# A change to a kernel

A Trainium2 kernel in raw Bass. Each change is traced through the code before it is run; then its result is given, and at the end why.

## The inputs

From the reference program:

~~~python
D_MODEL = 1024
BATCH = 1
SEQ = 256
DEPTH = 2
GRID_W = 64
CTX_LEN = 256
N_MOD = 6
EPS = 1e-6
D_CONV = D_MODEL // 2
CONV_WIDTH = 31
D_POOL = D_MODEL // 2
POOL_WINDOWS = (2, 4, 8, 16)
POOL_GROUP = D_POOL // len(POOL_WINDOWS)
EVEN_IN = 2 * D_CONV + D_POOL
EVEN_MIX = D_CONV + D_POOL
MLA_HEADS = 4
Q_LORA = D_MODEL // 4
KV_LORA = D_MODEL // 8
QK_NOPE = 128
QK_ROPE = 64
V_HEAD = 128
DIFF_HEADS = 4
DIFF_QK = 64
DIFF_V = 128
DIFF_QK_COLS = DIFF_HEADS * 2 * DIFF_QK
Q_COLS = Q_LORA + DIFF_QK_COLS
KV_COLS = KV_LORA + QK_ROPE + DIFF_QK_COLS + DIFF_HEADS * DIFF_V
ODD_IN = Q_COLS + KV_COLS
ODD_MIX = MLA_HEADS * V_HEAD + DIFF_HEADS * DIFF_V
MLA_SCALE = (QK_NOPE + QK_ROPE) ** -0.5
DIFF_SCALE = DIFF_QK ** -0.5
ROPE_BASE = 10000.0
Q_BLOCK = 128
N_EXPERTS = 32
N_GROUPS = 8
EXPERTS_PER_GROUP = N_EXPERTS // N_GROUPS
TOP_K = 2
D_EXPERT = 256
N_EVEN = (DEPTH + 1) // 2
N_ODD = DEPTH // 2
kernel_name = "hybrid_conv_pool_mla_diffattn_moe_dit"
~~~

The reference program's inputs, by name, type and shape:

~~~text
x: float32 [1, 256, 1024]
c: float32 [1, 1024]
ctx: float32 [1, 256, 1024]
c_ctx: float32 [1024]
mod_w: float32 [2, 1024, 6144]
mod_b: float32 [2, 6144]
norm_g: float32 [2, 2, 1024]
even_w_in: float32 [1, 1024, 1536]
conv_dw_w: float32 [1, 31, 512]
conv_dw_b: float32 [1, 512]
conv_ln_g: float32 [1, 512]
conv_ln_b: float32 [1, 512]
pool_w: float32 [1, 4, 128, 128]
pool_scale: float32 [1, 512]
even_w_out: float32 [1, 1024, 1024]
odd_w_in: float32 [1, 1024, 1984]
mla_g_cq: float32 [1, 256]
mla_w_uq: float32 [1, 256, 768]
mla_g_ckv: float32 [1, 128]
mla_w_ukv: float32 [1, 128, 1024]
qk_g_mla: float32 [1, 2, 192]
qk_g_diff: float32 [1, 2, 64]
diff_lambda: float32 [1, 4, 64]
diff_sub_g: float32 [1, 128]
odd_w_out: float32 [1, 1024, 1024]
router_w: float32 [1024, 32]
router_b: float32 [32]
moe_w_gate: float32 [2, 32, 1024, 256]
moe_w_up: float32 [2, 32, 1024, 256]
moe_w_down: float32 [2, 32, 256, 1024]
~~~

## The kernel

This version passes the check below. Parts that the changes do not touch are left out, as marked.

~~~python
from contextlib import ExitStack
import math
import numpy as np
import concourse.bass as bass
from concourse import mybir
P = 128
D = 1024
KC = D // P
NT = 4
HALF = 256
TOK = 512
N_MOD = 6
# ... lines 13 to 21 left out
ST = 64
# ... lines 23 to 49 left out
def constants():
# ... lines 51 to 73 left out
    row, col = (t // 64).astype(np.float32), (t % 64).astype(np.float32)
# ... lines 75 to 81 left out
R_TAPS = 128
# ... lines 83 to 104 left out
    for kind in OIN:
# ... lines 106 to 139 left out
        at = free.pop(0)
# ... lines 141 to 151 left out
def generator_kernel(nc, a, out):
    STREAM = stream_plan()
    where = {u: n for n, u in enumerate(STREAM)}
    PLACES = slot_plan(STREAM)
    with ExitStack() as ctx:
# ... lines 157 to 159 left out
        def sem(name):
            if name not in sems:
                sems[name] = ctx.enter_context(nc.semaphore(name))
            return sems[name]
# ... lines 164 to 167 left out
        csg = sb("csg", [P, 16])
        mods = sb("mods", [P, 2, N_MOD, KC, 2])
        gsc = sb("gsc", [P, 2, 2, KC, 2])
        rw = sb("rw", [P, KC, EXPERTS])
        X = sb("X", [P, NT, D])
# ... lines 173 to 175 left out
        GB = sb("GB", [P, 2, D])
        pw = GB[:, :, :].rearrange("p a d -> p (a d)")[:, 1088:1600].rearrange("p (g d) -> p g d", g=4)
        MR = sb("MR", [P, 2, 512])
        rows = MR[:, 0, 0:384].rearrange("p (b d) -> p b d", b=3)
        WORK = sb("WORK", [P, 8576])
# ... lines 181 to 186 stand in the diff
            s, e = CONST[name]
            return cst[:, s + lo:(e if hi is None else s + hi)]
        ident = C("ident")
        used = [0]
        def cut(n):
            used[0] += n
            return small[:, used[0] - n:used[0]]
        ss = cut(4)
        rstd = cut(4)
        XS = {"a": B[:, :].rearrange("p (i d) -> p i d", i=NT), "m": WORK[:, 0:4096].rearrange("p (i d) -> p i d", i=NT)}
# ... lines 197 to 261 left out
        PBANK = (0, 1, 4, 5)
# ... lines 263 to 279 left out
        ROW_GATES = [GB[:, 1, 0:512], GB[:, 1, 512:1024], MR[:, 0, :], MR[:, 1, :]]
# ... lines 281 to 289 left out
        last_tok = csg[:, 0:2]
        SPREAD = [(t, h) for t in range(NT) for h in (0, 1)]
# ... lines 292 to 294 left out
        PP = wk[:, 2288:2288 + 2176].rearrange("p (g s t) -> p g s t", g=4, s=2)
        CV = wk[:, 4464:4464 + 2048].rearrange("p (m t) -> p m t", m=4)
        ACC = [wk[:, 6512 + 512 * i:7024 + 512 * i] for i in (0, 1)]
        SGL = [wk[:, 7536 + 512 * i:8048 + 512 * i] for i in (0, 1)]
# ... lines 299 to 306 stand in the diff
                self.eng, self.s, self.n = eng, sem(name), 0
            def __call__(self, ins):
                self.n += 1
                ins.then_inc(self.s, 1)
# ... lines 311 to 314 left out
        SUMS = [[MR[:, h, :] for h in (0, 1)], [B[:, 2048 + 512 * h:2560 + 512 * h] for h in (0, 1)],
                [B[:, 3072 + 512 * h:3584 + 512 * h] for h in (0, 1)], [wk[:, 512 * h:512 * h + 512] for h in (0, 1)]]
        SUM_STEPS = {6: 2, 7: 1, 8: 3, 9: 1, 11: 9, 13: 9, 14: 5}
        def freed(n):
# ... lines 319 to 323 left out
            if u[0] == "win":
                return ("glu_mm", 4 * u[1] + 4) if u[1] < 2 else ("pool_mm", 4)
            if u[0] == "wout":
                return "out_mm", 8 * u[1] + (u[2] + 1) * (4, 2)[u[1]]
            if u[0] == "oin":
                return "proj_mm", 1 + max(i for i, it in enumerate(ITEMS) if it[0] == u[1])
# ... lines 330 to 353 left out
        ssq = cut(16)
        rs = cut(16)
        ssr = cut(4)
        mx = cut(4)
        nb = cut(4)
        es = cut(4)
        ri = cut(16)
        oss = cut(2)
# ... lines 362 to 368 stand in the diff
        def count(i, kinds):
            return sum(it[0] in kinds for it in ITEMS[:i])
        OUT_BANKS = ((4, 5, 6), (0, 1))
        NORMED = ("kd", "ckv", "ql", "qd", "qm", "kvm")
        BLOCKS = {"kd": 4, "qd": 4, "ckv": 1, "ql": 2, "qm": 3, "kvm": 3}
        def project_pe(pe, loaded, sum_columns):
            def source(i):
# ... lines 376 to 380 left out
                dst = bank[PBANK[i % 4]]
                if kind in OIN:
# ... lines 383 to 387 left out
                    for k in range(KC):
                        mm = pe.matmul(dst[:, 0:hi - lo], hT[:, k, t * P:(t + 1) * P], w[:, k, :], start=k == 0, stop=k == KC - 1)
                else:
                    n = where[("lora",)]
                    lora = pieces(n)[0]
                    if kind == "kvm" and t == 0 and p == 0:
                        loaded(pe, n)
                        pe.wait_ge(sem("cols"), sum(it[0] in ("ckv", "ql") for it in ITEMS))
                    if kind == "qm":
                        for k in range(2):
                            mm = pe.matmul(dst[:, 0:384], cqT[:, k, (t - 2) * P:(t - 1) * P],
                                           lora[:, 768 * k + 384 * p:768 * k + 384 * p + 384], start=k == 0, stop=k == 1)
                    else:
                        mm = pe.matmul(dst[:, :], ckvT[:, t * P:(t + 1) * P], lora[:, 1536 + 512 * p:2048 + 512 * p],
                                       start=True, stop=True)
                mm.then_inc(sem("proj_mm"), 1)
            def turn(i):
# ... lines 405 to 408 left out
                if c >= 2:
                    pe.wait_ge(sem("cols"), c - 1)
# ... lines 411 to 428 left out
        def attention_pe(pe, sum_rows):
            pe.wait_ge(sem("cols"), count(99, NORMED))
# ... lines 431 to 473 left out
            def turn_o(i):
# ... lines 475 to 477 left out
                pe.transpose(bank[6][:, 0:P], OR[i % 2], ident).then_inc(sem("o_turned"), 1)
# ... lines 479 to 490 left out
        def attention_scalar(act, gate_rows):
            def cols(i):
# ... lines 493 to 515 left out
                ins.then_inc(sem("cols"), 1)
# ... lines 517 to 550 left out
            def o_cols(i):
# ... lines 552 to 556 left out
                else:
                    act.wait_ge(sem("pv_mm"), i + 1)
                    act.activation(to, bank[VBANK[i % 2]][:, 0:P], ACT.Copy).then_inc(sem("o_cols"), 1)
# ... lines 560 to 566 left out
            def turned_probs(i):
# ... lines 568 to 570 left out
                act.activation(PT[i % 2], bank[4][:, :], ACT.Copy).then_inc(sem("pt_done"), 1)
# ... lines 572 to 582 left out
            gate_rows("a1", (1,), (2, 3))
        def moe_scalar(act, L, gate_rows, hcols, experts):
            nt, c, over, ntile = moe_plan(L)
            score = routing(L)["score"]
            if L == 0:
                act.wait_ge(sem("logit_parts"), 2)
                act.activation(MR[:, 0, 0:HALF], bank[0][:, 0:HALF], ACT.Copy).then_inc(sem("logit_rows"), 1)
            act.wait_ge(sem("logit_parts"), (3, 5)[L])
            act.activation(MR[:, 0, nt * P - HALF:nt * P], bank[1][:, 0:HALF], ACT.Copy).then_inc(sem("logit_rows"), 1)
# ... lines 592 to 594 left out
            act.wait_ge(sem("raw_scaled"), L + 1)
            act.activation(score[:, 32 * (nt - 2):32 * nt], score[:, 32 * (nt - 2):32 * nt], ACT.Sigmoid).then_inc(sem("scored"), 1)
            H2 = h2_order(nt)
            def h_rows(part):
                for n in part:
                    t, h = H2[n]
                    act.wait_ge(sem("h2_turned"), 8 * L + n + 1)
                    act.activation(B[:, 1024 * t + 512 * h:1024 * t + 512 * h + 512], bank[2 * (n % 2)][:, :], ACT.Copy).then_inc(sem("h2_rows"), 1)
            if L == 0:
                hcols("m0", 1, range(4), LAST_BANKS)
# ... lines 605 to 613 stand in the diff
                    act.activation(hw[:, 2048:3072].rearrange("p (s k j) -> p k s j", s=2, k=KC)[:, 4 * h:4 * h + 4],
                                   bank[7 - 7 * h][:, :].rearrange("p (k s j) -> p k s j", k=4, s=2), ACT.Copy).then_inc(sem("first_cols"), 1)
                else:
                    for k in range(4):
                        ins = act.activation(HG[1][0][:, 4 * h + k, :], bank[7 - 7 * h][:, ST * k:ST * k + ST], ACT.Identity,
                                             bias=mods[:, 1, 3, 4 * h + k, 1:2], scale=gsc[:, 1, 1, 4 * h + k, 1:2])
                    ins.then_inc(sem("first_cols"), 1)
            if L == 0:
                gate_rows(0, (3, 4))
# ... lines 623 to 645 left out
        def overflow_scalar(act, L):
            n = overflow_count(act, L)
            with act.If(n > 0):
                with act.Fori(0, n) as j:
                    for q in range(2):
# ... lines 651 to 653 left out
                        act.activation(HET[0].rearrange("p f s -> p (f s)"), bank[3][:, 0:DE], ACT.Copy).then_inc(sem(f"over_het{L}"), 1)
# ... lines 655 to 698 left out
        def overflow_vector(dve, L):
            c = moe_plan(L)[1]
            n = overflow_count(dve, L)
            with dve.If(n > 0):
# ... lines 703 to 705 left out
                with dve.Fori(0, n) as j:
# ... lines 707 to 709 left out
                    if L == 0:
                        g0, gd, s0, sd = ROW_GATES
                        mk = msk[:, bass.ds(j + 8 * c, 1)]
                        dve.scalar_tensor_tensor(out=OXS, in0=gd, scalar=mk, in1=g0, op0=ALU.mult, op1=ALU.add).then_inc(sem("over_t10"), 1)
# ... lines 714 to 724 left out
                    else:
                        dve.tensor_tensor(by_half(HG[1][0]), turned_halves(), by_half(gsc[:, 1, 1, :, 1:2].to_broadcast([P, KC, ST])), ALU.mult).then_inc(sem("over_t11"), 1)
                        dve.wait_ge(sem("over_t11"), 4 * j + 1)
                        dve.tensor_tensor(HG[1][0], HG[1][0], mods[:, 1, 3, :, 1:2].to_broadcast([P, KC, ST]), ALU.add).then_inc(sem("over_hg1"), 1)
# ... lines 729 to 748 left out
        def take_old(pool, L, dst, i):
            rows_ = moe_plan(L)[0] * P
            return pool.indirect_dma_start(dst, None, xa.rearrange(HALVES, h=2), bass.IndirectOffsetOnAxis(ap=smalli[:, i:i + 1], axis=0),
                                           bounds_check=2 * rows_ - 1, oob_is_err=False)
        def put_new(pool, L, src, i):
            rows_ = moe_plan(L)[0] * P
            dst = (xa, out[0])[L].rearrange(HALVES, h=2)
            return pool.indirect_dma_start(dst, bass.IndirectOffsetOnAxis(ap=smalli[:, i:i + 1], axis=0), src, None,
# ... lines 757 to 781 left out
                    pool.wait_ge(sem(f"over_stored{L}"), 16 * j + 16)
            with pool.Else():
                pool.nop()
            pool.nop()
# ... lines 786 to 792 stand in the diff
        LAST_BANKS = (4, 6, 7, 1)
        shifted = MR[:, 1, 256:256 + EXPERTS]
        shift_rows = MR[0:2, 1, 288:288 + EXPERTS]
        rws = MR[:, 1, 0:KC * EXPERTS].rearrange("p (k e) -> p k e", k=KC)
        RAWT = [B[:, 2048 + 1024 * j:3072 + 1024 * j] for j in (0, 1)]
        def x_tiles(tag):
            return (2, 3) if tag == "m1" else (0, 1, 2, 3)
        def norm_of(tag):
            return int(tag[1]), int(tag[0] == "m"), 3 * int(tag[0] == "m")
        def stream_cols(tag):
            return [(1, 0, 256)] if tag == "m1" else [(0, 0, 256), (1, 256, 512)]
        @block.sync
        def _(sp):
            def load(n, pairs):
# ... lines 807 to 831 left out
                if STREAM[n][0] == "gu" and STREAM[n][2] >= EXPERTS - 2:
                    (dst, src), = pairs
                    sp.dma_start(dst[:, 0:2048], src[:, 0:2048]).then_inc(sem(f"weights_in{at}"), 16)
                    if STREAM[n][2] == EXPERTS - 1:
                        for i in (n - 1, n):
                            (dst, src), = expert_sources(STREAM[i][1], STREAM[i][2], i, "gu")
                            sp.dma_start(dst[:, 2048:4096], src[:, 2048:4096]).then_inc(sem("last_halves"), 16)
                    return
                if STREAM[n][0] == "down" and STREAM[n][2] == STEPS - 1:
                    (dst, src), = pairs
                    sp.dma_start(dst[:, 0:2048], src[:, 0:2048]).then_inc(sem(f"weights_in{at}"), 16)
                    sp.dma_start(dst[:, 2048:4096], src[:, 2048:4096]).then_inc(sem("last_down"), 16)
                    return
                for dst, src in pairs:
                    sp.dma_start(dst, src).then_inc(sem(f"weights_in{at}"), 16)
            def save_rows(L):
                sp.wait_ge(sem("x_added"), (8, 20)[L])
                for j, t in enumerate(x_tiles(f"m{L}")):
                    sp.dma_start(xa[j * P:(j + 1) * P, :], X[:, t, :]).then_inc(sem("x_saved"), 16)
            sp.dma_start(rows[96:128, 0, :], a["norm_g"].rearrange("i n (c p) -> (i n c) p", p=P)).then_inc(sem("rows_in"), 16)
            sp.dma_start(rows[0:96, 0, :], a["mod_b"].rearrange("i (v p) -> (i v) p", p=P)).then_inc(sem("rows_in"), 16)
            sp.dma_start(rows[0:124, 1, :], a["conv_dw_w"][0].rearrange("t (c p) -> (t c) p", p=P)).then_inc(sem("rows_in"), 16)
# ... lines 854 to 867 left out
        def _(pe):
            pe.wait_ge(sem("rows_in"), 16 * 14)
# ... lines 870 to 872 left out
            pe.transpose(bank[7][:, 256:294], rows[0:NROWS3, 2, :], ident[0:NROWS3, 0:NROWS3]).then_inc(sem("par_turned"), 1)
# ... lines 874 to 910 left out
            def sum_rows():
                pe.wait_ge(sem("sum_done"), 4 * TAPS + 2 * KC)
                pe.wait_ge(sem("exp_done"), len(UNITS))
                for h in range(2):
                    pe.matmul(bank[2 + h][:, :], C("ones").to_broadcast([P, P]), SUMS[0][h], start=True, stop=True).then_inc(sem("gate_mms"), 1)
            def sum_moe_rows():
                pe.wait_ge(sem("sum_done"), 4 * TAPS + 8 * KC)
                pe.wait_ge(sem("gate_rows"), gates_before("a1") + 1)
                for h in range(2):
                    mm = pe.matmul(bank[2][ST * h:ST * h + ST, :], C("ones").to_broadcast([P, ST]), SUMS[3][h], start=True, stop=True)
                mm.then_inc(sem("gate_mms"), 1)
# ... lines 922 to 945 left out
            def turn_raw(L, j):
                pe.wait_ge(sem("x_added"), (7, 19)[L] + j)
                for h in range(2):
                    if j == 1 and h == 1:
                        pe.wait_ge(sem("logit_rows"), (1, 4)[L])
                    for k in range(4):
                        mm = pe.transpose(bank[RAW_BANKS[j][h]][:, k * P:(k + 1) * P], X[:, 2 + j, 512 * h + k * P:512 * h + (k + 1) * P], ident)
                    mm.then_inc(sem("raw_turned"), 1)
            def shift_row(L):
                for k in range(KC):
                    mm = pe.matmul(bank[7][0:2, 0:EXPERTS], mods[:, L, 3, k, :], rw[:, k, :], start=k == 0, stop=k == KC - 1)
                mm.then_inc(sem("logit_parts"), 1)
            def turn_last(tag, ks):
                at = 4 * (tag == "m0")
                pe.wait_ge(sem("xs"), 4 * nth(tag) + 2 + at // 2)
                for k in ks:
                    if k >= 4:
                        pe.wait_ge(sem("ht_0"), ht_before(tag, 0) + at + k - 3)
                    for j in range(2):
                        mm = pe.transpose(bank[LAST_BANKS[k % 4]][:, j * P:(j + 1) * P], XS["m"][:, 2 + j, k * P:(k + 1) * P], ident)
                    mm.then_inc(sem("turned"), 1)
            def gates(tag, L, v, streams, banks):
                n = 0
                for s in streams:
                    for h in range(2):
                        for c in range(4):
                            mm = pe.matmul(bank[banks[n]][:, c * P:(c + 1) * P],
                                           mods[:, L, v, 4 * h + c, s:s + 1].to_broadcast([P, P]), ident, start=True, stop=True)
                        mm.then_inc(sem("gate_mms"), 1)
                        n += 1
            def moe_gates(banks):
                for n, col in enumerate((mods[:, 0, 5, :, 0:1], gdiff.unsqueeze(2))):
                    for c in range(4):
                        for h in range(2):
                            k = 4 * h + c
# ... lines 981 to 995 stand in the diff
                    w = slot(n)
                    loaded(pe, n)
                    for j, t in enumerate(tiles):
# ... lines 999 to 1006 left out
            def route(L):
# ... lines 1008 to 1012 left out
                def turn_logits(n, b, tiles):
                    pe.wait_ge(sem("logit_rows"), n)
                    for j, t in enumerate(tiles):
                        mm = pe.matmul(bank[b][:, j * 32:j * 32 + 32], MR[:, 0, t * P:(t + 1) * P], C("sel32"), start=True, stop=True)
                    mm.then_inc(sem("logits"), 1)
                if L == 0:
                    for i in range(2):
                        pe.wait_ge(sem(f"ht_{i}"), ht_before("m0", i) + 4)
# ... lines 1021 to 1023 left out
                pe.matmul(bank[4][:, 0:EXPERTS], ident[0:2, 1:2].to_broadcast([2, P]), shift_rows, start=True, stop=True)
# ... lines 1025 to 1031 left out
                def h_rows(part):
                    for n in part:
# ... lines 1034 to 1040 left out
                        for k in range(4):
                            mm = pe.transpose(bank[2 * (n % 2)][:, k * P:(k + 1) * P], hT[:, 4 * h + k, t * P:(t + 1) * P], ident)
                        mm.then_inc(sem("h2_turned"), 1)
                if L == 0:
                    turn_last("m0", range(4))
                    h_rows(range(2))
                    turn_last("m0", range(4, KC))
# ... lines 1048 to 1051 left out
                pe.matmul(bank[5][:, 0:n8], C("lower"), G[:, 0:n8], start=True, stop=False)
                for s in range(nt):
                    mm = pe.matmul(bank[5][:, 8 * s + 8:n8].rearrange("p (b g) -> p b g", g=8), C("ones").to_broadcast([P, P]),
                                   G[:, 8 * s:8 * s + 8].unsqueeze(1).to_broadcast([P, nt - s, 8]), start=False, stop=s == nt - 1)
# ... lines 1056 to 1062 stand in the diff
                for h in range(2):
                    if L == 0:
                        pe.wait_ge(sem("h2_rows"), 6 + 2 * h)
                    for k in range(4):
# ... lines 1067 to 1080 left out
            def experts(L):
                c = moe_plan(L)[1]
                G0, U0 = GROUPS * L, STEPS * L
                def turn_rows(g, s):
# ... lines 1085 to 1094 left out
                    for i in range(4):
                        mm = pe.transpose(bank[0][:, i * P:(i + 1) * P], XSG[L][s][:, i * P:(i + 1) * P], ident)
                    mm.then_inc(sem(f"hg_turned_{s}"), 1)
                def gate_up(u, s, middle=None):
# ... lines 1099 to 1110 left out
                    dst = bank[7] if s else bank[1 + u % 2]
# ... lines 1112 to 1121 left out
                def turn_hidden(u, s):
                    if u == 0 and s == 0:
                        pe.wait_ge(sem("gate_rows"), gates_before(f"m{L}") + (2, 1)[L])
# ... lines 1125 to 1208 left out
            def pool_rows(g):
# ... lines 1210 to 1216 left out
                mm.then_inc(sem("pool_mm"), 1)
# ... lines 1218 to 1238 left out
            gates("a0", 0, 2, (0, 1), (0, 1, 2, 3))
# ... lines 1240 to 1242 left out
            for g in range(4):
                pe.wait_ge(sem("pooled"), g + 1)
                pe.matmul(bank[4 + g][:, :], pw[:, g, :], mixT[:, g, :], start=True, stop=True).then_inc(sem("pool_mm"), 1)
            def out_half(i, ks):
                h, j = divmod(i, NT)
# ... lines 1248 to 1257 left out
            pe.wait_ge(sem("gate_rows"), 4)
            for t in range(NT):
                for m in range(4):
                    mm = pe.transpose(bank[t][:, m * P:(m + 1) * P], CV[:, m, t * P:(t + 1) * P], ident)
# ... lines 1262 to 1265 left out
            for m in range(4):
                for t in range(NT):
                    mm = pe.transpose(bank[m][:, t * P:(t + 1) * P], LNS[:, t, m * P:(m + 1) * P], ident)
                mm.then_inc(sem("ln_turned"), 1)
            mod_turn(6)
            for i in range(8):
# ... lines 1272 to 1282 stand in the diff
            turn_pair("m0", 0, range(4, KC))
            turn_raw(0, 0)
            turn_raw(0, 1)
            for i in range(2):
                pe.wait_ge(sem(f"ht_{i}"), ht_before("m0", i) + 4)
# ... lines 1288 to 1291 left out
            turn_pair("a1", 0, range(4))
            mod(7)
            turn_pair("a1", 0, range(4, KC))
            turn_pair("a1", 1, range(KC))
            for i in range(2):
                pe.wait_ge(sem(f"ht_{i}"), ht_before("a1", i) + 8)
# ... lines 1298 to 1309 left out
        def _(act):
            r1 = "(o p) -> o p"
            for r, n, src in ((R_CCTX, 8, a["c_ctx"].rearrange(r1, p=P)), (R_C, 8, a["c"][0].rearrange(r1, p=P)),
# ... lines 1313 to 1316 left out
                act.dma_start(rows[r - 256:r - 256 + n, 2, :], src).then_inc(sem("rows_in"), 16)
            act.wait_ge(sem("par_ready"), 1)
            act.activation(csg[:, :], par[:, R_CCTX:R_CCTX + 16], ACT.Sigmoid).then_inc(sem("sig_done"), 1)
            def square_rows(tag, order):
                if tag == "a0":
                    act.wait_ge(sem("x_in"), 64)
                for j in order:
                    t = x_tiles(tag)[j]
                    if tag[0] == "m":
                        act.wait_ge(sem("x_added"), 16 * norm_of(tag)[0] + len(x_tiles(tag)) + j + 1)
                    if tag == "a1":
                        act.wait_ge(sem("x_added"), 8 + 2 * t + 2)
                    act.activation(XS[tag[0]][:, t, :], X[:, t, :], ACT.Square,
                                   accum_out=ss[:, t:t + 1]).then_inc(sem("ss"), 1)
            def mod_copy(i):
                act.wait_ge(sem("mod_mm"), i + 1)
                act.activation(MR[:, i % 2, :], bank[MOD_BANK[i]][:, :], ACT.Copy).then_inc(sem("mod_rows"), 1)
# ... lines 1334 to 1340 left out
            def hcols(tag, i, ks=range(0, KC, 2), banks=(0, 1, 2, 3)):
                L, n, v = norm_of(tag)
                act.wait_ge(sem("gsc"), 2 * L + n + 1)
                s, lo, hi = stream_cols(tag)[i]
                for k in ks:
                    u = KC * i + k
                    act.wait_ge(sem("turned"), 16 * nth(tag) + u + 1)
                    if tag == "m0" and u == 6:
                        act.wait_ge(sem("x_added"), 7)
                    act.activation(hT[:, k, lo:hi], bank[banks[u % 4]][:, 0:HALF], ACT.Identity,
                                   bias=mods[:, L, v, k, s:s + 1], scale=gsc[:, L, n, k, s:s + 1]).then_inc(sem("ht_0"), 1)
            def shift_row(L):
                act.wait_ge(sem("logit_parts"), (1, 4)[L])
                act.activation(shift_rows, bank[7][0:2, 0:EXPERTS], ACT.Copy).then_inc(sem("logit_rows"), 1)
            def raw_cols(L, j, h):
                act.wait_ge(sem("raw_turned"), 4 * L + 2 * j + h + 1)
                act.activation(RAWT[j][:, 512 * h:512 * h + 512], bank[RAW_BANKS[j][h]][:, :], ACT.Copy).then_inc(sem("raw_cols_0"), 1)
            def gate_rows(tag, streams, banks):
                n = 0
                for s in streams:
                    for h in range(2):
                        act.wait_ge(sem("gate_mms"), gates_before(tag) + n + 1)
                        act.activation(GB[:, s, 512 * h:512 * h + 512], bank[banks[n]][:, :], ACT.Copy)\
                           .then_inc(sem("gate_rows"), 1)
                        n += 1
            def moe_gate_rows(L, banks):
                for n, b in enumerate(banks):
                    act.wait_ge(sem("gate_mms"), gates_before(f"m{L}") + n + 1)
                    act.activation(GM[n], bank[b][:, :], ACT.Copy).then_inc(sem("gate_rows"), 1)
            def experts(L):
# ... lines 1371 to 1376 left out
                def hidden_cols(u, s):
                    act.wait_ge(sem(f"he_turned_{s}"), U0 + u + 1)
                    act.activation(HET[s].rearrange("p f s -> p (f s)"), bank[3 + s][:, 0:DE], ACT.Copy).then_inc(sem(f"het_{s}"), 1)
# ... lines 1380 to 1414 left out
            for u in range(0, 2 * KC, 2):
                i, k = divmod(u, KC)
                act.wait_ge(sem("turned"), u + 1)
                act.activation(hT[:, k, 256 * i:256 * i + 256], bank[u % 4][:, 0:HALF], ACT.Copy).then_inc(sem("ht_0"), 1)
            mod_copy(1)
            act.wait_ge(sem("gsc"), 1)
            act.wait_ge(sem("ht_0"), 8)
            for k in range(0, KC, 2):
                for s, lo, hi in stream_cols("a0"):
                    act.activation(hT[:, k, lo:hi], hT[:, k, lo:hi], ACT.Identity,
                                   bias=mods[:, 0, 0, k, s:s + 1], scale=gsc[:, 0, 0, k, s:s + 1]).then_inc(sem("ht_0"), 1)
# ... lines 1426 to 1430 left out
            def pool_in(g):
                act.wait_ge(sem("pool_mm"), g + 1)
                act.activation(PP[:, g, :, PADP:PADP + HALF], bank[4 + g % 2][:, :].rearrange("p (s t) -> p s t", s=2), ACT.Copy)\
# ... lines 1434 to 1442 left out
            act.wait_ge(sem("pads"), 2)
# ... lines 1444 to 1452 left out
            for g in range(4):
                act.wait_ge(sem("pool_mm"), 4 + g + 1)
                act.activation(mixT[:, 4 + g, :], bank[4 + g][:, :], ACT.Identity, scale=par[:, R_PSC + g:R_PSC + g + 1])\
                   .then_inc(sem("pool_out"), 1)
            gate_rows("a0", (0, 1), (0, 1, 2, 3))
            mod_copy(6)
            for m in range(4):
                act.wait_ge(sem("ln_turned"), NT + m + 1)
                if m >= 2:
                    act.wait_ge(sem("mix_done"), m - 1)
# ... lines 1463 to 1468 stand in the diff
            hcols("m0", 0, (4, 6))
            raw_cols(0, 0, 0)
            raw_cols(0, 0, 1)
            raw_cols(0, 1, 0)
            square_rows("m0", (3,))
            moe_scalar(act, 0, moe_gate_rows, hcols, experts)
            square_rows("a1", range(4))
            mod_copy(7)
            hcols("a1", 0)
            hcols("a1", 1)
            attention_scalar(act, gate_rows)
            moe_gate_rows(1, (2,))
            square_rows("m1", (0,))
# ... lines 1482 to 1486 left out
            square_rows("m1", (1,))
            moe_scalar(act, 1, moe_gate_rows, hcols, experts)
        def attention_vector(dve, link, mod_sum, sum_columns):
            tt, ts, red = dve.tensor_tensor, dve.tensor_scalar, dve.tensor_reduce
            la = brow[:, B_LAM:B_LAM + 256].rearrange("p (a b d) -> p a b d", a=2, b=2)
            dve.wait_ge(sem("brow_in"), 64)
            dve.wait_ge(sem("ht_1"), ht_before("a1", 1) + 8)
# ... lines 1494 to 1496 left out
            def rope(rows_, n, t, out_):
                r4 = rows_.rearrange("p (n a d) -> p n a d", n=n, a=2)
                cosb = C("cos", 32 * (t - 2), 32 * (t - 1)).unsqueeze(1).to_broadcast([P, 2 * n, 32])
                sinb = C("sin", 32 * (t - 2), 32 * (t - 1)).unsqueeze(1).to_broadcast([P, 2 * n, 32])
# ... lines 1501 to 1507 left out
                tt(o4[:, :, 0, :], c4[:, :, 0, :], s4[:, :, 1, :], ALU.subtract)
# ... lines 1509 to 1523 left out
            def rows_of(i):
# ... lines 1525 to 1538 left out
                if kind == "kvm":
                    two = src[:, :].rearrange("p (h d) -> p h d", h=2)[:, :, 0:P]
                    tt(qn[:, 0:256].rearrange("p (h d) -> p h d", h=2), two, rb_, ALU.mult).then_inc(sem("item_dve"), 1)
                    tt(rt.rearrange("p (h d) -> p h d", h=2), KR[:, t, :].unsqueeze(1).to_broadcast([P, 2, 64]),
                       r.unsqueeze(2).to_broadcast([P, 2, 64]), ALU.mult).then_inc(sem("rows_done"), 1)
# ... lines 1544 to 1623 left out
        def _(dve):
# ... lines 1625 to 1628 left out
            dve.memset(YP[:, :, :, PADC + HALF:], 0.0).then_inc(sem("pads"), 1)
            dve.memset(PP[:, :, :, 0:PADP], 0.0)
            dve.memset(PP[:, :, :, PADP + HALF:], 0.0).then_inc(sem("pads"), 1)
            dve.wait_ge(sem("pads"), 2)
# ... lines 1633 to 1637 left out
            tt(cs[:, :, 0:2].rearrange("p k s -> p s k"), csg.rearrange("p (s k) -> p s k", s=2),
               par[:, R_CCTX:R_CCTX + 16].rearrange("p (s k) -> p s k", s=2), ALU.mult).then_inc(sem("par_ready"), 1)
            def mod_columns(i):
                L, v = MOD_PAIRS[i]
                r = R_MODB + 48 * L + 8 * v
                dve.wait_ge(sem("mod_turned"), i + 1)
                tt(mods[:, L, v, :, :].rearrange("p (h c) s -> p h c s", h=2), bank[7][:, 0:16].rearrange("p (c h s) -> p h c s", c=4, h=2),
                   par[:, r:r + 8].rearrange("p (h c) -> p h c", h=2).unsqueeze(3).to_broadcast([P, 2, 4, 2]), ALU.add).then_inc(sem("mod_cols"), 1)
            def mod_sum(n):
# ... lines 1647 to 1653 stand in the diff
                    dve.wait_ge(sem("sum_done"), 4 * TAPS + n - 1)
                w, c, acc = columns(unit, 1024 * (k % 4) + 512 * h, 512), cs[:, k, 1:2], SUMS[j][h]
                if k == 0 and j in (1, 2):
                    ins = ts(acc, w, c, None, ALU.mult)
# ... lines 1658 to 1660 left out
            def sum_columns(j, n):
                r = R_MODB + 48 + 8 * (j + 2)
                dve.wait_ge(sem("mod_turned"), 7 + j + n)
                tt(mods[:, 1, j + 2:j + 2 + n, :, :].rearrange("p v k s -> p (v k) s"),
                   bank[7][:, 16 * j:16 * (j + n)].rearrange("p (k s) -> p k s", s=2),
                   par[:, r:r + 8 * n].unsqueeze(2).to_broadcast([P, 8 * n, 2]), ALU.add).then_inc(sem("mod_cols"), 1)
            def norm_scale(L, n):
                dve.wait_ge(sem("mod_cols"), (2, 5, 8, 9)[2 * L + n])
                g = par[:, R_NORM + 16 * L + 8 * n:R_NORM + 16 * L + 8 * n + 8]
                for s in range(2):
                    ins = dve.scalar_tensor_tensor(out=gsc[:, L, n, :, s], in0=mods[:, L, 3 * n + 1, :, s], scalar=1.0, in1=g, op0=ALU.add, op1=ALU.mult)
                ins.then_inc(sem("gsc"), 1)
# ... lines 1673 to 1676 left out
            def norm_rows(tag):
                L, n, v = norm_of(tag)
                if tag == "a1":
# ... lines 1680 to 1685 left out
            def hcols(tag, i, ks):
                L, n, v = norm_of(tag)
                dve.wait_ge(sem("gsc"), 2 * L + n + 1)
                s, lo, hi = stream_cols(tag)[i]
                for k in ks:
                    u = KC * i + k
                    dve.wait_ge(sem("turned"), 16 * nth(tag) + u + 1)
                    ts(hT[:, k, lo:hi], bank[u % 4][:, 0:HALF], gsc[:, L, n, k, s:s + 1], mods[:, L, v, k, s:s + 1],
                       ALU.mult, ALU.add).then_inc(sem("ht_1"), 1)
            def raw_weights(L):
                dve.wait_ge(sem("gsc"), 2 * L + 2)
                dve.wait_ge(sem("pool_w_in"), 32)
                dve.wait_ge(sem("gate_mms"), gates_before(f"a{L}") + (4, 2)[L])
                tt(rws, rw[:, :, :], gsc[:, L, 1, :, 1:2].to_broadcast([P, KC, EXPERTS]), ALU.mult)
            def raw_logits(L):
# ... lines 1701 to 1709 left out
                else:
                    dve.wait_ge(sem("rstd"), 4 * nth("m1") + 2)
# ... lines 1712 to 1716 left out
                ins.then_inc(sem("raw_scaled"), 1)
            def add_out(L, streams):
                nj = 2 * len(streams)
                dve.wait_ge(sem("gate_rows"), gates_before(f"a{L}") + 2 * len(streams))
                for h in range(2):
                    for j in range(nj):
                        i = h * nj + j
                        last = i == 2 * nj - 1
                        if i >= 2:
                            dve.wait_ge(sem("x_added"), 16 * L + i - 1 + last)
# ... lines 1727 to 1731 left out
                        if last:
                            x = X[:, NT - 1, 512:1024]
                            dve.wait_ge(sem("out_used"), 8 * L + i + 1)
                            tt(x, x, OUTT[L][i % 2], ALU.add).then_inc(sem("x_added"), 1)
# ... lines 1736 to 1739 left out
            def route(L):
                nt, c, over, ntile = moe_plan(L)
                r = routing(L)
                dve.wait_ge(sem("brow_in"), 64)
# ... lines 1744 to 1749 left out
                m1, m2, m3 = (r["m12"][:, nt * 8 * i:nt * 8 * i + nt * 8] for i in range(3))
# ... lines 1751 to 1834 left out
                tt(brhs[:, 0:nv * nt * ntile].rearrange("p (t v n) -> p t v n", t=nt, v=nv), mask.unsqueeze(2).to_broadcast([P, nt, nv, ntile]),
                   vals.unsqueeze(3).to_broadcast([P, nt, nv, ntile]), ALU.mult).then_inc(sem("onehot"), 1)
# ... lines 1837 to 1854 left out
            def experts(L):
                c = moe_plan(L)[1]
                G0, U0 = GROUPS * L, STEPS * L
                def rows_in(g):
                    name, before = ROWS_IN[g % 3]
                    dve.wait_ge(sem(name), (32 * (g // 3) + 32, before + 16 * (g // 3) + 16)[L])
                def scaled_rows(g, s):
# ... lines 1862 to 1868 left out
                    g0, gd, s0, sd = ROW_GATES
# ... lines 1870 to 1873 left out
                def group_cols(g, s):
                    dve.wait_ge(sem(f"hg_turned_{s}"), turned_by(L, g))
                    if L == 1:
                        link(tt(by_half(HG[1][0]), turned_halves(), by_half(gsc[:, 1, 1, :, 1:2].to_broadcast([P, KC, ST])), ALU.mult))
                        tt(HG[1][0], HG[1][0], mods[:, 1, 3, :, 1:2].to_broadcast([P, KC, ST]), ALU.add).then_inc(sem("hg_0"), 1)
# ... lines 1879 to 1888 left out
                def out_rows(g, s):
# ... lines 1890 to 1901 left out
                    rows_in(g)
                    dve.tensor_tensor(YO[s], YO[s], XR[L][g % 3][s], ALU.add).then_inc(sem(f"y_rows_{s}"), 1)
                def last_places():
                    for i in range(2):
                        dve.wait_ge(sem(f"hg_turned_{i}"), GROUPS - 1)
                    for i in range(2):
                        for t in range(NT):
                            ins = ts(LAST_HOT[i][:, t * P:t * P + P], C("iota128"), last_tok[:, i:i + 1], float(NOROW - t * P), ALU.subtract, ALU.is_equal)
# ... lines 1910 to 1912 left out
                        out_rows(g, 1)
                    with dve.Else():
                        bump(dve, [("vector_chain", 1), ("y_used_1", 1)] + [("y_rows_1", 1)] * (g < GROUPS - 1))
                    dve.nop()
# ... lines 1917 to 1922 stand in the diff
                    hidden(u, 0)
                    if q == 0 and g:
                        out_rows(g - 1, 0)
                        if c == 2:
# ... lines 1927 to 1952 left out
            for j in range(4):
                scaled("a0", j)
# ... lines 1955 to 1961 left out
            dve.wait_ge(sem("gsc"), 1)
            dve.wait_ge(sem("ht_1"), 8)
            for k in range(1, KC, 2):
                for s, lo, hi in stream_cols("a0"):
                    ts(hT[:, k, lo:hi], hT[:, k, lo:hi], gsc[:, 0, 0, k, s:s + 1], mods[:, 0, 0, k, s:s + 1],
                       ALU.mult, ALU.add).then_inc(sem("ht_1"), 1)
            for m in range(4):
# ... lines 1969 to 1973 left out
                for j in range(TAPS):
                    col = R_TAPS + 4 * j + m
                    src, w, acc = YP[:, m, :, j:j + HALF], par[:, col:col + 1], s3(ACC[j % 2])
# ... lines 1977 to 1988 left out
            for t in range(NT):
                dve.wait_ge(sem("ln_turned"), t + 1)
                link(dve.bn_stats(stats[:, 6 * t:6 * t + 6], bank[t][:, :]))
                dve.bn_aggr(mv[:, 2 * t:2 * t + 2], stats[:, 6 * t:6 * t + 6]).then_inc(sem("ln_stats"), 1)
            dve.wait_ge(sem("ln_rstd"), 1)
            for t in range(NT):
                ts(LNS[:, t, :], bank[t][:, :], mv[:, 2 * t:2 * t + 1], lrs[:, t:t + 1], ALU.subtract, ALU.mult).then_inc(sem("ln_rows"), 1)
            dve.wait_ge(sem("mod_cols"), 6)
            tt(gdiff, mods[:, 0, 5, :, 1], mods[:, 0, 5, :, 0], ALU.subtract)
            for m in range(4):
                dve.wait_ge(sem("sig_done"), m + 6)
                tt(mixT[:, m, :], mixT[:, m, :], SGL[m % 2], ALU.mult).then_inc(sem("mix_done"), 1)
# ... lines 2001 to 2008 stand in the diff
            raw_logits(0)
            route(0)
            experts(0)
            overflow_vector(dve, 0)
            for n, (t, h) in enumerate(SPREAD):
                dve.wait_ge(sem("ln_turned"), 2 * NT + n + 1)
                dve.wait_ge(sem(("x_in", "x_back")[t // 2]), (96, 32)[t // 2])
                x = X[:, t, 512 * h:512 * h + 512]
                tt(x, x, bank[SPREAD_BANKS[n]][:, :], ALU.add).then_inc(sem("x_added"), 1)
            norm_rows("a1")
# ... lines 2019 to 2027 left out
        def _(pool):
            link = Chain(pool, "pool_chain")
            pool.dma_start(cst[:, :], a["const"][:, 0:NCONST - 4 * HALF]).then_inc(sem("const_in"), 16)
            def power(dst, src, n, scale, name):
                link(pool.tensor_scalar(dst, src, scale, EPS, ALU.mult, ALU.add))
                pool.tensor_tensor(dst, dst, C("half", 0, 1).to_broadcast([P, n]), ALU.pow).then_inc(sem(name), 1)
# ... lines 2034 to 2040 left out
            def add_out(L, tiles):
                for h in range(2):
                    for j, t in enumerate(tiles):
                        i = h * len(tiles) + j
                        if i < 2 * len(tiles) - 1:
                            pool.wait_ge(sem("out_used"), 8 * L + i + 1)
                            x = X[:, t, 512 * h:512 * h + 512]
                            pool.tensor_tensor(x, x, OUTT[L][i % 2], ALU.add).then_inc(sem("x_added"), 1)
                        if h == 1:
# ... lines 2050 to 2055 stand in the diff
                        pool.wait_ge(sem(f"y_rows_{s}"), (GROUPS - 1) * L + g + 1)
                        put_new(pool, L, YO[s], 48 + g * c + s).then_inc(sem(f"y_stored_{s}"), 16)
                def take_group(g):
                    for s in range(c):
# ... lines 2060 to 2075 left out
            rstd_of("a0")
# ... lines 2077 to 2081 left out
            for at, src in ((B_RB, a["router_b"]), (B_QKM, a["qk_g_mla"][0].rearrange("a d -> (a d)")),
                            (B_QKD, a["qk_g_diff"][0].rearrange("a d -> (a d)")), (B_LAM, a["diff_lambda"][0].rearrange("a d -> (a d)"))):
                n = src.shape[0]
                pool.dma_start(brow[:, at:at + n], src.partition_broadcast(P)).then_inc(sem("brow_in"), 16)
            pool.wait_ge(sem("const_in"), 32)
            for g, w in enumerate(WINDOWS):
# ... lines 2088 to 2091 left out
                while k < w:
                    width -= k
                    dst = TA if src is not TA else TB
                    link(pool.tensor_tensor(dst[:, :, 0:width], src[:, :, 0:width], src[:, :, k:k + width], ALU.add))
                    src, k = dst, 2 * k
                dst = TA if src is not TA else TB
# ... lines 2098 to 2100 left out
                pool.tensor_tensor(s3, dst[:, :, 0:HALF], PP[:, g, :, PADP:PADP + HALF], ALU.subtract).then_inc(sem("pooled"), 1)
            pool.wait_ge(sem("ln_stats"), NT)
# ... lines 2103 to 2109 left out
            pool.dma_start(MR[0:1, :, :].rearrange("p a d -> p (a d)"), a["mod_b"][1:2, 2 * D:3 * D]).then_inc(sem("brow_in"), 16)
# ... lines 2111 to 2121 left out
            pool.dma_start(wk[0:1, 0:1024], a["mod_b"][1:2, 5 * D:6 * D]).then_inc(sem("brow_in"), 16)
# ... lines 2123 to 2131 left out
def packed(inputs):
    def cols(w, pieces):
# ... lines 2134 to 2164 left out
~~~

## The check

Each version is built for the chip and then run in the instruction-level simulator with its race detector on. The run must end, and the outputs must be finite and agree with the reference within bounds. A version can fail by a data race, a semaphore race, a deadlock, NaN or inf, wrong values, a read of memory that it has not written, or a refusal by the build. The simulator fills memory that was never written with NaN and refuses most reads of bytes that still belong to an earlier tile.

## Change 1, to the kernel above

~~~diff
--- before.py
+++ after.py
@@ -181,6 +181,7 @@
         small = sb("small", [P, 860])
         smalli = sb("smalli", [P, 72], U32)
         bank = [ctx.enter_context(nc.psum_tensor(f"bank{i}", [P, 512], F32)) for i in range(8)]
+        gd = nc.dram_tensor("gate_rows", (32, P), F32, kind="Internal").ap()
         xa = nc.dram_tensor("x_rows", (TOK, D), F32, kind="Internal").ap()
         HALVES = "t (h c) -> (t h) c"
         def C(name, lo=0, hi=None):
@@ -299,8 +300,9 @@
         TA = GB[:, 0, 0:544].rearrange("p (s t) -> p s t", s=2)
         TB = GB[:, :, :].rearrange("p a d -> p (a d)")[:, 544:1088].rearrange("p (s t) -> p s t", s=2)
         LNS = hT[:, 0:4, :]
-        stats = cut(24)
-        mv = cut(8)
+        gate_cols = cut(32)
+        stats, mv = gate_cols[:, 0:24], gate_cols[:, 24:32]
+        gate_parts = MR[0:32, 1, 384:512]
         lrs = cut(4)
         class Chain:
             def __init__(self, eng, name):
@@ -362,7 +364,6 @@
         ors = cut(2)
         lam = cut(8)
         gdiff = cut(8)
-        gsc_diff, shift_diff = csg[:, 8:16], mv
         subs = cut(1)
         lamp = OR[0]
         OUTT = [[hw[:, 3072:3584], MR[:, 0, :]], [wk[:, 1024:1536], wk[:, 1536:2048]]]
@@ -605,9 +606,6 @@
                 h_rows(range(2))
                 hcols("m0", 1, range(4, KC), LAST_BANKS)
                 h_rows(range(2, 8))
-                for n, b in enumerate((1, 3, 4, 6)):
-                    act.wait_ge(sem("gate_mms"), gates_before("r0") + n + 1)
-                    act.activation(ROW_GATES[n], bank[b][:, :], ACT.Copy).then_inc(sem("gate_rows"), 1)
             for h in range(2):
                 act.wait_ge(sem("first_mm"), 2 * L + h + 1)
                 if c == 2:
@@ -786,7 +784,7 @@
         def nth(tag):
             return ("a0", "m0", "a1", "m1").index(tag)
         def gates_before(tag):
-            return {"a0": 0, "r0": 4, "m0": 8, "a1": 10, "m1": 12}[tag]
+            return {"a0": 0, "m0": 4, "a1": 6, "m1": 8}[tag]
         def ht_before(tag, i):
             return {"a0": (0, 0), "m0": (16, 16), "a1": (28, 20), "m1": (36, 28)}[tag][i]
         RAW_BANKS = ((4, 6), (5, 7))
@@ -981,15 +979,6 @@
                             mm = pe.matmul(bank[banks[n]][ST * h:ST * h + ST, c * P:(c + 1) * P], col[:, k, :].to_broadcast([P, ST]), ident,
                                            start=True, stop=True)
                     mm.then_inc(sem("gate_mms"), 1)
-            def row_gates(banks):
-                cols = (gsc[:, 0, 1, :, 0:1], gsc_diff.unsqueeze(2), mods[:, 0, 3, :, 0:1], shift_diff.unsqueeze(2))
-                for n, col in enumerate(cols):
-                    for c in range(4):
-                        for h in range(2):
-                            k = 4 * h + c
-                            mm = pe.matmul(bank[banks[n]][ST * h:ST * h + ST, c * P:(c + 1) * P], col[:, k, :].to_broadcast([P, ST]), ident,
-                                           start=True, stop=True)
-                    mm.then_inc(sem("gate_mms"), 1)
             def project_out(L, lhs, tiles):
                 for h in range(2):
                     n = where[("wout", L, h)]
@@ -1056,7 +1045,6 @@
                 mm.then_inc(sem("ranks"), 1)
                 if L == 0:
                     h_rows(range(4, 8))
-                    row_gates((1, 3, 4, 6))
                 pe.wait_ge(sem("first_hot"), L + 1)
                 pe.wait_ge(sem("mod_cols"), (7, 9)[L])
                 w = ST * c
@@ -1272,11 +1260,15 @@
                 if i >= 3:
                     pe.wait_ge(sem("out_used"), i - 2)
                     out_half(i, range(4))
+                if i == 4:
+                    pe.wait_ge(sem("ln_stats"), NT + 1)
+                    pe.transpose(bank[7][0:32, P:2 * P], gate_cols, ident).then_inc(sem("pool_mm"), 1)
                 for k in range(4, KC):
                     if i == 0:
                         pe.wait_ge(sem("mix_done"), k - 3)
                     if i == 7 and k == 6:
                         turn_pair("m0", 0, range(4))
+                        pe.wait_ge(sem("pads"), 3)
                         shift_row(0)
                     mm = out_half(i, (k,))
                 mm.then_inc(sem("out_mm"), 1)
@@ -1463,6 +1455,10 @@
                 gb = dict(bias=par[:, R_LNB + m:R_LNB + m + 1], scale=par[:, R_LNG + m:R_LNG + m + 1])
                 act.activation(mixT[:, m, :], bank[m][:, :], ACT.Identity, **gb)
                 act.activation(SGL[m % 2], bank[m][:, :], ACT.Sigmoid, **gb).then_inc(sem("sig_done"), 1)
+            act.wait_ge(sem("pool_mm"), 9)
+            act.activation(gate_parts, bank[7][0:32, P:2 * P], ACT.Copy).then_inc(sem("pads"), 1)
+            act.wait_ge(sem("pads"), 3)
+            act.dma_start(gd[:, :], gate_parts).then_inc(sem("rows_in"), 16)
             square_rows("m0", range(3))
             hcols("m0", 0, (0, 2))
             shift_row(0)
@@ -1647,7 +1643,7 @@
                 j, k, h = n // (2 * KC), n // 2 % KC, n % 2
                 unit = where[("mod",) + SUMMED[j] + (k // 4,)]
                 if n in (0, 6 * KC):
-                    dve.wait_ge(sem("brow_in"), 96 if n else 80)
+                    dve.wait_ge(sem("brow_in"), 224 if n else 208)
                 if n % KC == 0:
                     loaded(dve, unit)
                 if n >= 2:
@@ -1917,6 +1913,8 @@
                 if L == 0:
                     link(dve.memset(YO[1], 0.0))
                 dve.wait_ge(sem("gate_rows"), gates_before(f"m{L}") + (2, 1)[L])
+                if L == 0:
+                    dve.wait_ge(sem("brow_in"), 192)
                 two = [second_tile(dve, L, g) for g in range(GROUPS)] if c == 2 else None
                 for u in range(STEPS):
                     g, q = divmod(u, 2)
@@ -2001,8 +1999,10 @@
             mod_columns(6)
             norm_scale(0, 1)
             dve.wait_ge(sem("gsc"), 2)
-            tt(gsc_diff, gsc[:, 0, 1, :, 1], gsc[:, 0, 1, :, 0], ALU.subtract)
-            tt(shift_diff, mods[:, 0, 3, :, 1], mods[:, 0, 3, :, 0], ALU.subtract)
+            for at, v in ((0, gsc[:, 0, 1]), (16, mods[:, 0, 3])):
+                dve.tensor_copy(gate_cols[:, at:at + 8], v[:, :, 0])
+                ins = tt(gate_cols[:, at + 8:at + 16], v[:, :, 1], v[:, :, 0], ALU.subtract)
+            ins.then_inc(sem("ln_stats"), 1)
             raw_weights(0)
             add_out(0, (0, 1))
             hcols("m0", 0, (5, 7))
@@ -2050,6 +2050,15 @@
                             rstd_tile(f"m{L}", j)
             def experts(L):
                 nt, c, over, ntile = moe_plan(L)
+                if L == 0:
+                    pool.wait_ge(sem("x_added"), 8)
+                    pool.wait_ge(sem("raw_scaled"), 1)
+                    pool.wait_ge(sem("rows_in"), 15 * 16)
+                    pool.wait_ge(sem("brow_in"), 64)
+                    for n, dst in enumerate(ROW_GATES):
+                        for h in range(2):
+                            row = gd[8 * n + 4 * h:8 * n + 4 * h + 4, :].rearrange("c p -> (c p)")
+                            pool.dma_start(dst[ST * h:ST * h + ST, :], row.partition_broadcast(ST)).then_inc(sem("brow_in"), 16)
                 pool.wait_ge(sem("slots_ready"), L + 1)
                 def store(g):
                     for s in range(c):
~~~

### Trace

1. Hunks in order.
 - `gd`: DRAM (32,128) fp32.
 - `gate_cols = cut(32)` replaces `cut(24)` and `cut(8)`; `gate_parts = MR[0:32, 1, 384:512]`.
 - `gsc_diff` and `shift_diff` go.
 - Scalar: four copies into `ROW_GATES` go, with four `gate_rows`.
 - `gates_before` loses "r0"; m0, a1, m1 drop by 4.
 - PE: `row_gates` and its call go, with four `gate_mms`; banks 1, 3, 4, 6.
 - PE out loop: transpose into bank 7 at i == 4 (`ln_stats`, `pool_mm`); `pads` wait before `shift_row(0)`.
 - Scalar: bank 7 to `gate_parts` (`pads`), DMA to `gd` (`rows_in`).
 - Vector: `mod_sum` waits become 208 and 224; `experts(0)` waits 192; `gate_cols` is filled, `ln_stats` +1.
 - Pool `experts(0)`: four waits and 8 broadcast DMAs (`brow_in`).

2. Layout. `cut(32)` equals 24+8, so space is unchanged. The loop writes columns 0:8 = gsc stream 0, 8:16 = its difference, 16:24 = shift stream 0, 24:32 = its difference. The transpose makes row 8n+k hold vector n, feature k*128+p. The DMA for n, h reads rows 8n+4h to 8n+4h+3, flattened to 512, into partitions 64h to 64h+63. For n=0, h=0 that is rows 0..3; for n=2, h=1 rows 20..23; for n=3, h=1 rows 28..31. The removed code put k = 4h+c at columns c*128 of the same partitions. The order matches `g0, gd, s0, sd = ROW_GATES`. Values agree.

3. Name `gd`: do the local `g0, gd, s0, sd` unpackings hide the DRAM tensor? They sit inside `overflow_vector` and the vector `experts`, both separate functions from the scalar and Pool users. Closed on the printed lines.

4. Overwriting `stats` and `mv`. Readers are `bn_aggr` and the `LNS` loop, both earlier on Vector and covered by its `dve.wait_ge(sem("gsc"), 2)` before the overwrite, and presumably the Pool producer of `ln_rstd`, which Vector has waited for before `LNS`. The new sources: `dve.wait_ge(sem("gsc"), 2)` follows `norm_scale(0, 1)`, so gsc is settled, and `dve.wait_ge(sem("mod_cols"), 6)` comes earlier on Vector, so mods is settled too. Only the last of the four writes increments `ln_stats`; the Trainium skill's PSUM page calls the VectorE queue strict FIFO, and engine-attached updates fire on completion. The count is 4 from `bn_aggr` plus 1 = 5 = `NT + 1`. Pool's wait for 4 cannot take the fifth, since Vector waits `ln_rstd` first.

5. The transpose. Input [128,32], identity [128,128], output [32,128] at bank 7 columns 128:256: legal, PE to PSUM, fp32. Is bank 7 busy? `mod_columns(6)` reads it on Vector, before `ln_stats` 5. `OUT_BANKS[0]` is 4, 5, 6, so the open accumulation group is not in bank 7. The next printed PE write is `shift_row(0)` at i == 7, k == 6, after `pads` 3, incremented by the scalar copy out of bank 7. `turn_pair` feeds banks 0..3 as `hcols` reads `bank[u % 4]`. `turn_raw(0, 1)` with bank 7 comes later. No collision follows.

6. Deadlock around i == 4. PE needs `ln_stats` 5; Vector reaches it after `mod_turned` for 6 (PE issued it before the out loop) and `sig_done`, which Scalar gives before its new wait. Already at i == 3 PE needs `out_used` 1, given in `add_out`, which is after the new vector writes. Scalar waits `pool_mm` 9: 4 from `pool_rows`, 4 from the `pw` matmuls, 1 new. PE's path to the transpose needs `out_used` 2, and the first two products of Vector's `add_out` need gates already copied and no Pool addition, so nothing behind Scalar's new wait. It closes.

7. `pads`: two memset increments, and Scalar waits 2 before it adds the third; Vector's own wait for 2 is early. No other increment can stand in on the printed lines.

8. `gate_parts`. Columns 384:512 of `MR[:, 1]` lie apart from `rws` 0:256, `shifted` 256:288 and `shift_rows` 288:320. `mod_copy(5)` had filled the half; its PE reader precedes `mod_turn(6)`, hence precedes `pool_mm` 9. `mod_copy(6)` uses half 0. The DMA source is ready: the copy raises `pads` to 3 and Scalar waits for it before `act.dma_start(gd...)`.

9. `rows_in`. PE's start waits 16*14; the new DMA is the fifteenth and is causally after PE's transpose, so it cannot satisfy the early wait. Pool waits 15*16 before reading `gd`. That also ends the read of `gate_parts` before `ROW_GATES[3]` overwrites it.

10. The 8 loads now write `GB[:, 1]` and all of `MR` earlier than the removed copies did. Who still uses those bytes?
 - `GB[:, 1]`: the a0 gates, read by Vector's `add_out`. `x_added` 8 includes the last addition, issued by Vector itself after its last gate product. `pw` and `TB` were finished earlier.
 - `MR[:, 0]`: `OUTT[0][1]`, finished by `x_added` 8; then logit rows, read by PE in `turn_logits`.
 - `MR[:, 1]`: `rws`, `shift_rows`, `shifted`.
 `raw_scaled` 1 is the last instruction of `raw_logits(0)`, whose output tiles 2 and 3 Scalar then passes to the sigmoid. Those scores derive from the `rws` products, through `logit_parts` 3, the second logit copy and `turn_logits`. Scalar copies tiles 0 and 1 first, and PE is in order, so tiles 0 and 1 are turned first if the calls follow that order. The call lines and the body of `raw_logits` are left out, as is the home of the routing scratch; nothing printed places scratch or a later reader in these bytes.

11. Does Pool block something by waiting early? `slots_ready`, its former first wait, comes from `route(0)`, which Vector runs after `raw_logits(0)`. Waiting for `raw_scaled` and `x_added` 8 is therefore no stronger, and the gate store depends on nothing that Pool issues after its new waits. No cycle.

12. `brow_in`. Four loads give 64; Pool waits 64 before issuing eight more, so the waits for 64 in `route` cannot be met by a mixture. 64 + 128 = 192, waited by Vector before `second_tile` and the step loop, the printed place from which `scaled_rows` can run. The two `mod_b` rows then give 208 and 224, as the new `mod_sum` waits say. Could the `MR` row load fill in for a missing one at 192? It targets `MR[0:1]`, printed after Pool's left-out middle section; layer 0 must be done with `ROW_GATES` by then, so it follows Vector's wait. All eight share one semaphore, but the full total is awaited, which the skill's DMA page requires.

13. Removed counts. `gate_rows` and `gate_mms`: a0 4, m0 2 (to 6), a1 2 (to 8), m1 from 8. The dictionary reads 0, 4, 6, 8. PE's literal `gate_rows` 4 is before all that. `turn_hidden` waits 4 + 2 = 6, after both `moe_gate_rows` copies. Banks 1, 3, 4, 6 lose a writer and a reader only; the old row-gate writes had no wait of their own after `h_rows`, so the earlier readers were already ordered there.

14. Operand rules. `row` is one-dimensional, and `src.partition_broadcast(P)` is printed with such a source; the destination is [64,512] of matching count. Neither DMA touches PSUM. `gsc[:, 0, 1]` followed by `[:, :, 0]` gives [P,8], the shape of the destination.

15. Weighing. No printed line yields a fault. The riskiest access is the early load into `ROW_GATES[2]` and `[3]` over the logit rows, `rws` and `shifted`; `pool.wait_ge(sem("raw_scaled"), 1)` closes it, with the left-out routing lines as the remaining doubt, which would show as a data race. The forecast is that it passes.

Verdict before the run: it passes the check (chance of passing: 77 in 100).

### Result

The version passed the check. It also gave the right result on a Trainium2 chip.

## Why change 1 passed

A near version failed with a semaphore race:

~~~text
SemaphoreRace: Pool (I-7765) increments semaphore 234:brow_in from 64 to 80 and is not ordered after DVE (I-5694)'s wait for it >= 64, which can be met by Pool (I-7684) (incremented it to 16), Pool (I-7685) (incremented it to 32), Pool (I-7686) (incremented it to 48), Pool (I-7687) (incremented it to 64) and also by Pool (I-7685) (incremented it to 32), Pool (I-7686) (incremented it to 48), Pool (I-7687) (incremented it to 64) and this update: on hardware the wait may pass after either.
~~~

From that version to this one:

~~~diff
--- before.py
+++ after.py
@@ -2055,4 +2055,5 @@
                     pool.wait_ge(sem("raw_scaled"), 1)
                     pool.wait_ge(sem("rows_in"), 15 * 16)
+                    pool.wait_ge(sem("brow_in"), 64)
                     for n, dst in enumerate(ROW_GATES):
                         for h in range(2):
~~~

The change adds eight DMAs to `brow_in`, which already counted the four `brow` loads. `route` waits for it with `dve.wait_ge(sem("brow_in"), 64)`. The place most easily broken is the step from 64 to 80.

Pool's added `pool.wait_ge(sem("brow_in"), 64)` keeps it right. All four loads must land before the first `ROW_GATES` load is issued, so nothing but those four can take the count to 64.

The near version lacks only that line. Its message names Pool I-7765, which takes `brow_in` from 64 to 80, and DVE I-5694, which waits for 64. Three old loads plus the new one would also meet that wait, with one `brow` load still in flight. I-5694 is likely the wait in `route(0)`. Waiting on `raw_scaled` does not help, since `raw_logits(0)` raises it before `route(0)` waits.

The rule comes from the message. The Trainium skill's page on DMA says the same: in-flight DMAs sharing a semaphore can fill each other's counts, and issue on one queue does not order completion. The later count holds as well: 64 + 8 * 16 = 192, the full total that Vector awaits in `experts(0)`.

The trace in hindsight. The forecast was right. Step 12 decided it: "so the waits for 64 in `route` cannot be met by a mixture" rules out the very mixture that the near version's message shows once the line is gone. Step 15 put the greatest risk on the `raw_scaled` wait; the near version still had that wait and failed on `brow_in`. The end of step 10 (routing scratch, call order of the logit turns) and, in step 12, the order of the later `mod_b` load rested on left-out lines. The pass settles both for the detector; the chip run shows only a right result there.

To carry over. When new DMAs are added to a semaphore that another engine waits on at an intermediate total, check that the issuing engine first waits for that total, or that the new DMAs are ordered after the other engine's wait, because DMAs issued earlier may complete later.
